# A change to a kernel

A Trainium2 kernel in raw Bass. Each change is traced through the code before it is run; then its result is given, and at the end why.

## The inputs

From the reference program:

~~~python
D_MODEL = 2048
BATCH = 1
SEQ = 256
DEPTH = 2
N_META = 16
CONF_W = 1024
CONF_K = 31
SC_W = 1024
SC_K = 3
AB_SIZES = (CONF_W, CONF_W, SC_W, SC_W, SC_W)
AB_IN = sum(AB_SIZES)
GLA_HEADS = 4
GLA_DK = 128
GLA_DV = 256
GLA_QK = GLA_HEADS * GLA_DK
GLA_V = GLA_HEADS * GLA_DV
GLA_RANK = 16
GLA_GATE_NORM = 16.0
GLA_CHUNK = 64
GLA_SIZES = (GLA_QK, GLA_QK, GLA_V, GLA_V, GLA_RANK)
RW_HEADS = 16
RW_N = 64
RW_W = RW_HEADS * RW_N
RW_DECAY_RANK = 64
RW_A_RANK = 64
RW_G_RANK = 128
RW_SIZES = (RW_W, RW_W, RW_W, RW_DECAY_RANK, RW_A_RANK, RW_G_RANK)
GLA_COLS = sum(GLA_SIZES)
RW_COLS = sum(RW_SIZES)
CD_IN = GLA_COLS + RW_COLS
RW_GN_EPS = 64e-5
D_FF = 5632
FFN_K = 3
EPS = 1e-6
LN_EPS = 1e-5
N_EVEN = (DEPTH + 1) // 2
N_ODD = DEPTH // 2
_first_inputs = first_inputs
_narrow_inputs = first_inputs
DEPTH_2 = 1
BRANCH_WIDTH = 1024
N_BRANCH = 3
A_HEADS = 8
A_KEY = 128
A_VAL = BRANCH_WIDTH // A_HEADS
A_FDIM = A_HEADS * A_KEY
A_CHUNK = 64
B_HEADS = 8
B_CONV = 4
def setup_inputs(seed=0):
    out = dict(first_inputs(seed))
    for name, value in second_inputs(seed + 1).items():
        if name != "x":
            out[name + "_2"] = value
    return out
def setup_inputs(seed=0):
    import zlib
    import numpy as np
    out = dict(_drawn_inputs(seed))
    spreads = {}
    factors = {'ssd_d_2': 64.0}
    for name, (base, spread) in spreads.items():
        noise = np.random.default_rng([zlib.crc32(name.encode()), seed]).standard_normal(out[name].shape)
        drawn = base * np.exp(spread * noise) if base else spread * noise
        out[name] = jnp.asarray(drawn.astype(out[name].dtype))
    for name, factor in factors.items():
        out[name] = (out[name] * factor).astype(out[name].dtype)
    return out
~~~

## The kernel

This version passes the check below. Parts that the changes do not touch are left out, as marked.

~~~python
import numpy as np
import concourse.bass as bass
from concourse import mybir
F32 = mybir.dt.float32
F32R = mybir.dt.float32r
I32 = mybir.dt.int32
ALU = mybir.AluOpType
ACT = mybir.ActivationFunctionType
P = 128
D = 2048
DK = D // P
META, SEQ = 16, 256
T = META + SEQ
TILES = [(0, META), (META, P), (META + P, P)]
CW = 1024 // P
CONF_K, SC_K, FFN_K, CONV_K = 31, 3, 3, 4
D_FF = 5632
FF = D_FF // P
FH = FF // 2
# ... lines 20 to 23 left out
GLA_COLS, GLA_GLR = 3088, 3072
DT_COL, GATE_COL = 8704, 8720
PART = 8
RING, SLOTS = 4, 4
# ... lines 28 to 32 left out
XBC = [8, 10, 0, 1, 2, 3, 9, 11, 4, 5, 6, 7]
BRANCHES = (2, 0, 1)
MIXED = 6
MIX = [(n, u) for n in BRANCHES for u in range(MIXED)] + [(n, u) for u in range(MIXED, DK) for n in BRANCHES]
# ... lines 37 to 41 left out
TWO = dict(dt=0, xbc=1, cz=13, f=21, q=29, i=37, bx=45, az=53, bz=61, mix=69)
# ... lines 43 to 60 left out
        self.n, self.jobs, self.base = n, jobs, 0
# ... lines 62 to 64 left out
        self.last = [max(v for v, x in enumerate(self.parts) if x[0] == u) for u in range(len(jobs))]
# ... lines 66 to 69 left out
def plan(a):
    def tiles(ap, first, per, kt=DK):
        view = ap.rearrange("(k p) n -> p k n", p=P)[:, 0:kt, :]
        return [(kt, P, lambda i, u=u: columns(view, first, i, per, u)) for u in range(per)]
    ab, cd, w2 = a["ab_w_in"][0], a["cd_w_in"][0], a["w_in_2"][0]
    ph = {}
    abv = ab.rearrange("(k p) n -> p k n", p=P)
    abo = a["ab_w_out"][0].rearrange("(k p) n -> p k n", p=P)
    jobs = [(DK, P, lambda i, c=first + P * t: abv[:, :, c:c + P]) for t in range(CW) for first in (1024, 0)]
# ... lines 79 to 82 left out
    def ffn(layer):
        for f in range(2):
            up = a["ffn_w_up"][layer]
            val, gate = tiles(up, f * FH * P, 2), tiles(up, D_FF + f * FH * P, 2)
# ... lines 87 to 89 left out
            jobs = []
# ... lines 91 to 100 left out
    jobs = [(DK, META, lambda i: cdv[:, :, GLA_GLR:GLA_COLS])]
# ... lines 102 to 114 left out
    jobs = [(DK, 16, lambda i: w2v[:, :, DT_COL:GATE_COL])] + [tile(7168 + P * t) for t in XBC]
# ... lines 116 to 119 left out
        jobs.append((CW, P, lambda i, u=u, n=n: wo[:, n * CW:(n + 1) * CW, u * P:(u + 1) * P]))
# ... lines 121 to 130 left out
def build(nc, a, out):
    ph = plan(a)
# ... lines 133 to 152 left out
    x2, _ = place("x2", [P, 2, DK, SEQ], F32R, x_off)
    x2_hi, x2_lo = x2[:, 0], x2[:, 1]
# ... lines 155 to 162 left out
    rw_mask, _ = place("rw_mask", [P, 4, P])
# ... lines 164 to 176 left out
    arena, arena_off = place("arena", [P, 20480])
    hid = [place(f"hid{n}", [P, 2, FH, w], F32R, arena_off)[0] for n, w in enumerate(HID_W)]
    hid_hi, hid_lo = ([buf[:, half] for buf in hid] for half in range(2))
    ps = nc.alloc_psum_tensor("ps", [P, 8, 512], F32)
    def view(buf, first, *shape):
        n = 1
        for s in shape:
            n *= s
        v = buf[:, first:first + n]
        if len(shape) == 1:
            return v
        names = "abcd"[:len(shape)]
        return v.rearrange(f"p ({' '.join(names)}) -> p {' '.join(names)}", **dict(zip(names, shape)))
# ... lines 190 to 196 left out
    sem = nc.alloc_semaphore
    loaded = [sem(f"loaded{r}") for r in range(RING)]
    rounded = sem("rounded")
    split = sem("split")
    multiplied = sem("multiplied")
    drained = [sem(f"drained{b}") for b in range(2)]
    met = sem("met")
    params_in, masks_made = sem("params_in"), sem("masks_made")
    rows_turned = sem("rows_turned")
    x_turned, x_kept = sem("x_turned"), sem("x_kept")
    norm_sq, norm_hi, norm_lo = ({n: sem(f"norm_{what}{n}") for n in which}
                                 for what, which in (("sq", (4, 5)), ("hi", (0, 1, 2, 3, 5)), ("lo", (0, 1, 2, 3, 5))))
    norm_sum, norm_std, norm_xn = sem("norm_sum"), sem("norm_std"), sem("norm_xn")
    hid_tap, hid_silu, hid_made = sem("hid_tap"), sem("hid_silu"), sem("hid_made")
    hid_hi_made, hid_lo_made = sem("hid_hi_made"), sem("hid_lo_made")
    side_in = sem("side_in")
    seg_made = sem("seg_made")
    padded = sem("padded")
    out_turned, out_kept, out_stored = sem("out_turned"), [sem(f"out_kept{b}") for b in range(2)], sem("out_stored")
    zeroed = sem("zeroed")
    def trio(name):
        return sem(f"{name}_vector"), sem(f"{name}_scalar"), sem(f"{name}_tensor")
    def meet(eng, name):
        eng.drain().then_inc(met, 1)
        eng.wait_ge(met, 4 * MEETINGS[name])
    def part_early(pe):
        pe.drain().then_inc(met, 1)
    passed = sem("passed")
    def settle(eng):
        eng.sem_inc(passed, 1)
# ... lines 227 to 253 left out
    def run_phase(eng, p, work, prepare, last=False):
# ... lines 255 to 268 left out
    def result_ready(eng, p, i, u):
        eng.wait_ge(multiplied, i * len(p.parts) + (p.base + p.last[u] + 1 + SLOTS))
    def product(b, slot_, k, w, mh, ml, first, end):
        cols_ = mh.shape[-1]
        acc, hi, low = ps[0:w, b, 0:cols_], w_hi[:, slot_, k, 0:w], w_lo[:, slot_, k, 0:w]
# ... lines 274 to 278 left out
        return nc.tensor.matmul(acc, low, mh, start=False, stop=end)
    def halves(b):
        return ps[:, b, 0:SEQ], ps[:, b, SEQ:2 * SEQ]
    def multiply_job(pe, p, i, u, b, moving, kt, w, start, stop):
        for v in range(p.first[u], p.last[u] + 1):
            j, (_, k0, n) = p.base + v, p.parts[v]
            pe.wait_ge(split, i * len(p.parts) + (j + RING + 1))
            for k in range(n):
                mh, ml = moving(k0 + k)
                first, end = start and k0 + k == 0, stop and k0 + k == kt - 1
                last = product(b, j % SLOTS, k, w, mh, ml, first, end)
            last.then_inc(multiplied, 1)
# ... lines 291 to 295 left out
    def bank(name, u):
        return (results[name][0] + u) % 2
    def bank_free(pe, name, i, u):
        first, per = results[name]
        pe.wait_ge(drained[bank(name, u)], i * (per // 2) + ((first + u) // 2 + 1))
    def result_out(eng, name, i, u):
        first, per = results[name]
        eng.wait_ge(drained[bank(name, u)], i * (per // 2) + ((first + u) // 2 + 2))
    def phases_out(eng, name):
        first = results[name][0]
        for b in range(2):
            eng.wait_ge(drained[b], (first - b + 1) // 2 + 1)
# ... lines 308 to 334 left out
    def stream_tensor(pe, name, operand, grain=1):
        p, at = ph[name], [0, 0]
        def upto(pos):
            v_to = min(int(pos), len(p.parts))
            k_to = int((pos - v_to) * p.parts[v_to][2] / grain) * grain if v_to < len(p.parts) else 0
            while at[0] < v_to or at[1] < k_to and at[0] == v_to:
# ... lines 341 to 348 left out
                last = product(bank(name, u), (p.base + v) % SLOTS, k, w, mh, ml, k0 + k == 0, k0 + k == kt - 1)
                if k == n - 1:
                    last.then_inc(multiplied, 1)
# ... lines 352 to 370 left out
    sq_made, sq_used, sq_summed = sem("sq_made"), [sem(f"sq_used{b}") for b in range(2)], sem("sq_summed")
    BEHIND = {"ab_out": 0, "down01": 1, "cd_out": 2, "down11": 3, "out": 4}
    def square_tile(act, name, i, u, per, c0):
        act.wait_ge(sq_used[u % 2], i * (per // 2) + (BEHIND[name] * (DK // 2) + u // 2 + 1))
        nc.scalar.activation(sq_tile[name][:, u % 2, c0:T], tile_of(h, u, i, per)[:, c0:T], ACT.Square).then_inc(sq_made, 1)
# ... lines 376 to 459 left out
    def ffn_vector(dve, layer, f):
# ... lines 461 to 467 left out
        def work(i, u):
# ... lines 469 to 471 left out
            dst, acc = (f_gate if is_gate else f_val), ps[:, bank(name, u), 0:w]
# ... lines 473 to 479 left out
            mm.then_inc(drained[bank(name, u)], 1)
# ... lines 481 to 490 left out
        def add(i, u):
            if u % 2:
# ... lines 493 to 499 left out
                mm.then_inc(drained[b], 1)
# ... lines 501 to 527 left out
    conv_made, s_made, s_hi_made, s_lo_made, a_lo_made = (sem(name) for name in ("conv_made", "s_made", "s_hi_made", "s_lo_made", "a_lo_made"))
    tap_made, tap_used = sem("tap_made"), sem("tap_used")
# ... lines 530 to 542 left out
    def ab_scalar(act):
        def work(u):
            kind_, t = ab_kind(u)
            acc, free = ps[:, bank("ab", u), 0:T], drained[bank("ab", u)]
            if kind_ == "g":
                result_ready(act, ph["ab"], 0, u)
                nc.scalar.activation(ab_sig[:, t], acc, ACT.Sigmoid).then_inc(free, 1)
            elif kind_ in "bc":
                result_ready(act, ph["ab"], 0, u)
                nc.scalar.activation((ab_sb if kind_ == "b" else ab_sc)[:, t], acc, ACT.Copy).then_inc(free, 1)
# ... lines 553 to 597 left out
    def ab_vector(dve):
        def work(u):
            kind_, t = ab_kind(u)
            acc, free = ps[:, bank("ab", u), 0:T], drained[bank("ab", u)]
            if kind_ in "vx":
                result_ready(dve, ph["ab"], 0, u)
                result_out(dve, "ab", 0, u - 1)
                dst, by = (ab_a[:, t, CONF_K - 1:], ab_sig[:, t]) if kind_ == "v" else (ab_s[:, t, SC_K - 1:], ab_sc[:, t])
                nc.vector.tensor_tensor(dst, acc, by, ALU.mult).then_inc(free, 1)
            elif kind_ in ("os", "oa"):
                result_ready(dve, ph["ab"], 0, u)
                nc.vector.tensor_tensor(h[:, t], acc, h[:, t], ALU.add).then_inc(free, 1)
        upto = stream(dve, "ab", split_part, work)
        def conv():
            first = 4 * (VECTOR_TILES[-1] + 1) + 0.2
            for t in range(CONF_K):
                yield first + t * (CONV_END - first) / CONF_K
                dve.drain()
                for tile in VECTOR_TILES:
                    wt, dst = col("ab_conf_dw", t * CW + tile), ab_conv[:, tile]
# ... lines 618 to 622 left out
        def shorts():
            for k in range(CW):
                dst = ab_sig[:, k]
                for t in range(SC_K):
# ... lines 627 to 631 left out
                    else:
                        nc.vector.scalar_tensor_tensor(out=dst, in0=ab_s[:, k, t:t + T], scalar=wt, in1=dst, op0=ALU.mult, op1=ALU.add)
                result_out(dve, "ab", 0, AB["s"] + 3 * k)
                dve.drain()
                nc.vector.tensor_tensor(ab_sb[:, k], ab_sb[:, k], dst, ALU.mult).then_inc(s_made, 1)
# ... lines 637 to 702 left out
    GLA_V = order("biased", "shifted", "summed", "ends", "q_ready", "k_ready", *[f"{st}{hd}" for hd in range(GLA_H) for st in ("masked", "chained")], "end")
# ... lines 704 to 708 left out
    def gla_vector(dve):
# ... lines 710 to 734 left out
        result_out(dve, "mid", 0, MID["q"] + 2)
        result_out(dve, "mid", 0, MID["q"] + 3)
# ... lines 737 to 772 left out
    def gla_scalar(act):
# ... lines 774 to 778 left out
        nc.scalar.activation(g_e, g_e, ACT.Exp, scale=-1.0)
# ... lines 780 to 783 left out
        act.wait_ge(gla_v, GLA_V["summed"])
        done(nc.scalar.activation(g_x, g_cum, ACT.Exp, scale=1.0 / GLA_NORM))
        yield 12
        nc.scalar.activation(g_e, g_cum, ACT.Exp, scale=-1.0 / GLA_NORM)
# ... lines 788 to 791 left out
        done(nc.scalar.activation(g_end, g_end, ACT.Exp, scale=1.0 / GLA_NORM))
# ... lines 793 to 810 left out
        done(nc.scalar.activation(g_x, g_x, ACT.Exp, scale=-0.5))
    def gla_tensor(pe):
# ... lines 813 to 815 left out
        result_out(pe, "mid", 0, MID["glr"])
# ... lines 817 to 819 left out
        for hd, at in enumerate(HEAD_AT):
# ... lines 821 to 823 left out
            for u in range(2):
                result_out(pe, "mid", 0, MID["v"] + 2 * hd + u)
# ... lines 826 to 861 left out
    class Lane:
        def __init__(self, n):
# ... lines 864 to 888 left out
            self.row_sem = sem(f"rw{n}_rows")
    lanes = [Lane(n) for n in range(2)]
    rws_s, RWS_S = sem("rws_scalar"), order("low")
# ... lines 892 to 899 left out
    BODY_T = order(*body_stages("x", "p2", "p4", "p8", "y8", "z1", "w", "gh", "fe"), "s6", "s7", "s8", "out", "sums", "squares", "gate")
# ... lines 901 to 904 left out
    BODY_AT = dict(x1=5.5, m1=5.84, y1=5.84, tok1=6.14, p21=6.14, p2_1=6.14, p41=6.84, p4_1=6.84, q41=6.84, p81=7.2, p8_1=7.4,
                  y41=7.2, y81=7.71, diag=7.2, y8_1=7.71, z11=7.71, z1_1=7.71, t161=7.71, w1=7.71, t321=7.71, gh1=7.93,
                  gh_1=7.93, fe1=7.93, fe_1=7.93, x2=8.84, m2=8.84, y2=8.84, tok2=9.49, p22=9.7, p2_2=9.7, p42=9.91, p4_2=10.64,
                  q42=9.91, p82=10.64, p8_2=10.83, y42=10.64, y82=10.83, y8_2=10.83, z12=11.22, z1_2=11.22, t162=11.22, w2=11.22,
                  t322=11.22, gh2=11.46, gh_2=11.46, fe2=11.46, fe_2=11.46, s6=12.63, s6_=12.63, s7=12.63, s7_=12.63, s8=12.78,
                  s8_=12.78, out=13.16, y=13.16, sums=13.76, centred=13.76, squared=14.01, squares=14.01, log=14.01, gate=17.21,
# ... lines 911 to 917 left out
    def edge_vector(dve, lane_n):
        L, mult, add, sub, n = lanes[lane_n], ALU.mult, ALU.add, ALU.subtract, META
        X, Y = L.b + 1, L.b + 2
        for q in range(PAIRS_RW // 2):
# ... lines 922 to 969 left out
            for hh in range(2):
                mm = nc.vector.tensor_tensor(L.mm[0:n, hh, :, 0:n], ps[0:n, X + hh, 0:4 * n].rearrange("p (a b) -> p a b", a=4),
                                             rw_mask[0:n, :, 0:n], mult)
# ... lines 973 to 993 left out
    def body_vector(dve, lane_n):
        L, mult, add, sub, n = lanes[lane_n], ALU.mult, ALU.add, ALU.subtract, P
        B = L.b
        for q in range(PAIRS_RW // 2):
# ... lines 998 to 1004 left out
            for tt in BODY_TILES:
# ... lines 1006 to 1012 left out
                for hh in range(2):
                    nc.vector.tensor_tensor(L.mm[:, hh], ps[:, B + hh].rearrange("p (a b) -> p a b", a=4), rw_mask[:], mult)
# ... lines 1015 to 1091 left out
            tensor("gate")
            done(nc.vector.tensor_tensor(yo, ps[:, B, 0:CD_W], yo, mult))
    def edge_scalar(act, lane_n):
        L, n = lanes[lane_n], META
        X, Y = L.b + 1, L.b + 2
        for q in range(PAIRS_RW // 2):
# ... lines 1098 to 1104 left out
            nc.scalar.activation(L.prev, ps[:, X, 0:T], ACT.Tanh, bias=half_w0[:, p:p + 1], scale=0.5)
            nc.scalar.activation(L.a, ps[:, Y, 0:T], ACT.Tanh, bias=half_a0[:, p:p + 1], scale=0.5)
# ... lines 1107 to 1259 left out
    def body_tensor(pe, lane_n):
        L, n = lanes[lane_n], P
        B = L.b
        for q in range(PAIRS_RW // 2):
# ... lines 1264 to 1396 left out
            yield at("gate")
            scalar("log")
            done(nc.tensor.matmul(ps[:, B, 0:CD_W], side[:, 1024 + p * P:1024 + (p + 1) * P], z_g[:, TAIL:], start=True, stop=True))
    cd_hi, cd_lo, z_tap = sem("cd_hi"), sem("cd_lo"), sem("z_tap")
# ... lines 1401 to 1407 left out
    def cd_scalar(act):
        for g in range(2 + PAIRS_RW):
            src, x = cat_source(g)
            yield cd_cat_at(g)
            if g == 0:
                result_ready(act, ph["mid"], 0, MID["o"] - 1)
                act.wait_ge(gla_v, GLA_V["end"])
            elif g >= 2:
# ... lines 1416 to 1431 left out
    def mid_scalar(act):
        keep = {"k": 4, "q": 0, "v": 8}
        def work(u):
            name, t = what(u)
            if name in ("o", "y"):
                if name == "y":
                    result_out(act, "mid", 0, u)
                    square_tile(act, "cd_out", 0, t, 2, TAIL)
                return
            result_ready(act, ph["mid"], 0, u)
            acc, free = ps[:, bank("mid", u), 0:T], drained[bank("mid", u)]
            if name == "glr":
                nc.scalar.activation(g_low, ps[0:META, bank("mid", u), 0:T], ACT.Copy).then_inc(free, 1)
            elif name == "go":
                nc.scalar.activation(zg[:, 16 + t], acc, ACT.Silu).then_inc(free, 1)
            elif name == "rw":
# ... lines 1448 to 1455 left out
                nc.scalar.activation(z, acc, ACT.Copy, scale=ommu[:, tile:tile + 1]).then_inc(z_tap, 1)
            else:
                nc.scalar.activation(zg[:, keep[name] + t], acc, ACT.Copy).then_inc(free, 1)
        upto = stream(act, "mid", round_part, work)
        def low():
            yield MID_PARTS["pairs"] + 0.5
            for u in range(2):
                result_out(act, "mid", 0, MID["rw"] + u)
            nc.scalar.activation(z_low[0:64], z_low[0:64], ACT.Tanh)
# ... lines 1465 to 1467 left out
    def mid_vector(dve):
        def work(u):
            name, t = what(u)
            acc, free = ps[:, bank("mid", u), :], drained[bank("mid", u)]
            if name == "rw":
                tile, z = mid_rw(t)
                dve.wait_ge(z_tap, t + 1)
                nc.vector.scalar_tensor_tensor(out=z[:, 1:], in0=acc[:, 0:T - 1], scalar=col("cd_rw_mu", tile), in1=z[:, 1:],
                                               op0=ALU.mult, op1=ALU.add).then_inc(free, 1)
                dve.drain()
            elif name in ("o", "y"):
                result_ready(dve, ph["mid"], 0, u)
                x = h[:, t, TAIL:]
                nc.vector.tensor_tensor(x, acc[:, 0:CD_W], x, ALU.add).then_inc(free, 1)
# ... lines 1482 to 1498 left out
    S2 = SEQ
    TOKT = S2 // P
    HALF = [slice(0, 4), slice(4, 8)]
    SLOT = 2048
    def slot(n, *shape):
        buf, first = (arena, n * SLOT) if n < 10 else (spare, 0)
        return view(buf, first, *(shape or (CW, S2)))
    def log1p_vector(dve, e, s, s2, acc, step=lambda: None):
# ... lines 1507 to 1513 left out
        nc.vector.memset(acc, 2.0 / 17)
        dve.drain()
        for n in range(15, 0, -2):
            step()
            nc.vector.tensor_tensor(acc, acc, s2, ALU.mult)
            dve.drain()
            nc.vector.tensor_scalar(acc, acc, 2.0 / n, None, ALU.add)
            dve.drain()
        nc.vector.tensor_tensor(acc, acc, s, ALU.mult)
        dve.drain()
    def kind(u):
        name = [n for n in TWO if TWO[n] <= u][-1]
        return name, u - TWO[name]
    NX, GROUPS, SH = 12, 2, 16
    PAIRS = CW // GROUPS
    ROUNDS = CW // 2
    c_x, c_z, o_c = view(arena, 4 * SLOT, NX, S2), slot(8), slot(6)
    c_dt, c_e, c_s, c_s2, c_log, c_cum, c_dec = (arena[0:SH, 9 * SLOT + 256 * n:9 * SLOT + 256 * n + 256] for n in range(7))
# ... lines 1532 to 1534 left out
    c_btok, c_cb = view(arena, 2 * SLOT, TOKT, P), view(arena, 2 * SLOT + 256, TOKT, P)
    c_xtok, c_xend = view(arena, 2 * SLOT + 512, 2, TOKT, P), view(arena, 2 * SLOT + 1024, 2, P)
    c_state, c_grow = view(arena, 2 * SLOT + 1280, 2, P), view(arena, 2 * SLOT + 1536, 4, P)
    c_tok = view(arena, 9 * SLOT + 1792, 3, TOKT, SH)
    c_sq, c_std = slot(9), view(spare, 0, GROUPS, S2)
    x_tap, x_silu, dt_kept = sem("x_tap"), sem("x_silu"), sem("dt_kept")
    ssd_v, ssd_s, ssd_t = trio("ssd")
    SSD_V = order("summed", "tok", *[f"{st}{n}" for n in range(ROUNDS)
                                     for st in (*(("cb",) if n == 0 else ()), "sel", "turned0_", "turned1_", "xend", "scores0_", "scores1_", "y",
                                                *(("cb",) if n == 1 else ()))], "gated0", "gated1", "o_c")
    SSD_S = order("dt_e", "to_end", *[f"{st}{n}" for n in range(ROUNDS) for st in ("decay0_", "decay1_", "state")], "cz", "squared", "rstd")
# ... lines 1546 to 1550 left out
    h_q, h_b, h_a, h_k, h_v, h_z = slot(0), slot(1), slot(3, NH2 * TOKT, P), slot(4), slot(7), slot(8)
# ... lines 1552 to 1554 left out
    h_vtok, h_ktok = view(arena, 5 * SLOT, HB * TOKT, P), view(arena, 5 * SLOT + 1024, HB, P)
    h_state = view(arena, 5 * SLOT + 1536, HB, P)
# ... lines 1557 to 1566 left out
    HH_S = order("vtok0", "out0", "squared0", "rstd0", "silu", "vtok1", "out1", "squared1", "rstd1")
# ... lines 1568 to 1572 left out
    l_xc, l_r, l_i, l_h, l_z = slot(9), slot(4), slot(1), slot(3), slot(10)
# ... lines 1574 to 1579 left out
    LRU_S = order("lambda", "gates0", "gates1", "a0", "a1", "silu")
    LRU_T = order("gates0", "gates1")
    CAT_AT = {n: (first, (second - first) // 4) for n, first, second in
              ((2, arena_off + 4 * SLOT * 2, arena_off + 4 * SLOT * 6), (0, arena_off, arena_off + 4 * SLOT * 8),
               (1, x_off + 8 * DK * SEQ, arena_off + 4 * SLOT * 9))}
    CAT_ALL = {n: nc.alloc_sbuf_tensor_at(f"cat{n}", [P, step + SLOT], F32R, offset=first) for n, (first, step) in CAT_AT.items()}
# ... lines 1586 to 1592 stand in the diff
            nc.scalar.activation(CAT_HI[n][:, t], CAT[n][:, t], ACT.Copy).then_inc(cat_hi_made, 1)
    def cat_low(dve, n):
# ... lines 1595 to 1615 stand in the diff
        def work(u):
            name, t = kind(u)
            acc = ps[:, bank("two", u), 0:S2]
# ... lines 1619 to 1628 stand in the diff
                nc.scalar.activation(c_dt, ps[0:SH, bank("two", u), 0:S2], ACT.Copy).then_inc(drained[bank("two", u)], 1)
                act.drain()
                nc.scalar.activation(c_e, c_dt, ACT.Abs, bias=small[:, 0:1])
                nc.scalar.activation(l_lam[:, 0], cols("rglru_lambda_2", CW), ACT.Abs)
                act.drain()
                nc.scalar.activation(c_e, c_e, ACT.Exp, scale=-1.0).then_inc(ssd_s, 1)
                nc.scalar.activation(l_lam[:, 0], l_lam[:, 0], ACT.Exp, scale=-1.0).then_inc(lru_s, 1)
            elif name == "xbc":
# ... lines 1637 to 1649 stand in the diff
        act.wait_ge(ssd_v, SSD_V["summed"])
        done(nc.scalar.activation(c_dec, c_dec, ACT.Exp))
        for n, at in enumerate(SSD_AT):
            upto(at + 2)
            for e in range(2):
                h2 = slice(2 * e, 2 * e + 2)
                act.wait_ge(ssd_v, SSD_V[f"turned{e}_{n}"])
                nc.scalar.activation(c_grow[:, h2], ps[:, 2 + e].rearrange("p (a b) -> p a b", b=S2)[:, :, P:], ACT.Exp)
                done(nc.scalar.activation(c_l[:, h2], c_l[:, h2], ACT.Exp))
            upto(at + 6)
# ... lines 1660 to 1665 stand in the diff
            act.wait_ge(ssd_v, SSD_V[f"gated{half}"])
            mm = nc.scalar.activation(c_sq[:, t], c_x[:, t], ACT.Square)
        done(mm)
        upto(SSD_END + 4)
        act.wait_ge(ssd_t, SSD_T["sums"])
        nc.scalar.activation(c_std, ps[:, 2, :].rearrange("p (a b) -> p a b", b=S2), ACT.Ln, bias=eps[:, 0:1], scale=1.0 / 512)
        act.drain()
        done(nc.scalar.activation(c_std, c_std, ACT.Exp, scale=-0.5))
# ... lines 1674 to 1679 stand in the diff
        done(mm)
        for half, t in enumerate(HALF):
            upto(HG_READY[1] + half)
            nc.scalar.activation(h_e[0][:, t], h_b[:, t], ACT.Abs)
        act.drain()
        for half, t in enumerate(HALF):
# ... lines 1686 to 1691 left out
        for n in range(2, STEPS + 2):
# ... lines 1693 to 1698 left out
            else:
                e, b = h_e[0][:, HALF[n % 2]], h_b[:, HALF[n % 2]]
# ... lines 1701 to 1703 left out
        for g, at in enumerate(HH_AT):
# ... lines 1705 to 1712 left out
            done(nc.scalar.activation(h_o[:, HALF[g]], ps[:, 6:8].rearrange("p a (b c) -> p (a b) c", c=S2), ACT.Copy))
            act.drain()
            done(nc.scalar.activation(h_sq[:, HALF[g]], h_o[:, HALF[g]], ACT.Square))
            upto(at + 7)
            act.wait_ge(hh_t, HH_T[f"sums{g}"])
            r = h_rstd[:, HALF[g]]
            nc.scalar.activation(r, ps[:, 2:4].rearrange("p a (b c) -> p (a b) c", c=S2), ACT.Ln, bias=eps[:, 0:1], scale=1.0 / P)
# ... lines 1720 to 1725 stand in the diff
        cat_high(act, 0)
        done = lambda ins: ins.then_inc(lru_s, 1)
        for half, t in enumerate(HALF):
            upto(LRU_AT + 1 + 3 * half)
            act.wait_ge(lru_t, LRU_T[f"gates{half}"])
            for first, dst, bias in ((2 + 4 * half, l_r, "rglru_ba_2"), (4 - 2 * half, l_i, "rglru_bx_2")):
                for k in range(4):
                    mm = nc.scalar.activation(dst[:, 4 * half + k], ps[:, first + k // 2, (k % 2) * S2:(k % 2 + 1) * S2], ACT.Sigmoid,
                                              bias=col(bias, 4 * half + k))
                if dst is l_r:
                    upto(LRU_AT + 2 + 3 * half)
            done(mm)
        for half, t in enumerate(HALF):
            upto(LRU_STEP[half])
            act.wait_ge(lru_v, LRU_V[f"log_a{half}"])
            nc.scalar.activation(l_i[:, t], l_r[:, t], ACT.Tanh)
# ... lines 1742 to 1749 left out
        for half, t in enumerate(HALF):
            upto(LRU_STEP[6 + half])
            nc.scalar.activation(l_u[:, t], l_u[:, t], ACT.Exp, scale=-0.5)
        act.drain()
        for half, t in enumerate(HALF):
            upto(LRU_STEP[8 + half])
# ... lines 1756 to 1761 stand in the diff
        act.wait_ge(lru_v, LRU_V["o_b"])
        cat_high(act, 1)
        upto(len(ph["two"].parts))
    def two_vector(dve):
        taps = {"xbc": (c_x, XBC, "ssd_conv_w_2", NX), "bx": (l_xc, range(CW), "rglru_conv_w_2", CW)}
        def work(u):
            name, t = kind(u)
            acc = ps[:, bank("two", u), 0:S2]
            if name in taps:
                buf, tiles, weight, n = taps[name]
                dst = buf[:, tiles[t]]
                dve.wait_ge(x_tap, t + 1 + (NX if name == "bx" else 0))
                for back in range(1, CONV_K):
                    mm = nc.vector.scalar_tensor_tensor(out=dst[:, back:], in0=acc[:, 0:S2 - back], scalar=col(weight, (3 - back) * n + tiles[t]),
                                                        in1=dst[:, back:], op0=ALU.mult, op1=ALU.add)
# ... lines 1777 to 1784 stand in the diff
        dve.wait_ge(ssd_s, SSD_S["dt_e"])
        dve.wait_ge(seg_made, 3)
        moved = [6]
        def step():
            moved[0] += 1
# ... lines 1790 to 1798 left out
        nc.vector.tensor_tensor_scan(c_cum, seg[0:SH, 0:S2], c_s, 0.0, ALU.mult, ALU.add)
# ... lines 1800 to 1813 left out
        def scores(g):
            dve.wait_ge(ssd_t, SSD_T[f"cb{g}"])
            nc.vector.tensor_copy(c_btok, ps[:, 7, 0:S2].rearrange("p (a b) -> p a b", b=P))
            done(nc.vector.tensor_tensor(c_cb, ps[:, 7, S2:2 * S2].rearrange("p (a b) -> p a b", b=P),
                                         le[:].unsqueeze(1).to_broadcast([P, TOKT, P]), ALU.mult))
        scores(0)
        for n, at in enumerate(SSD_AT):
# ... lines 1821 to 1823 left out
            for e in range(2):
                dve.wait_ge(ssd_t, SSD_T[f"turned{e}_{n}"])
                for hh in range(2):
                    for j in range(TOKT):
                        hd = 2 * tile + 2 * e + hh
                        mm = nc.vector.tensor_scalar(c_l[:, 2 * e + hh, j], ps[:, 2 + e, hh * S2 + j * P:hh * S2 + (j + 1) * P],
                                                     c_tok[:, 0, j, hd:hd + 1], 0.0, ALU.subtract, ALU.min)
                done(mm)
            for e in range(2):
                upto(at + 2 + e)
                for j in range(TOKT):
                    for hh in range(2):
                        c0, hd = e * S2 + j * P + 64 * hh, 2 * tile + 2 * e + hh
# ... lines 1837 to 1853 left out
            for e in range(2):
                mm = nc.vector.scalar_tensor_tensor(out=c_x[:, tile + e], in0=c_x[:, tile + e], scalar=dskip[:, tile + e:tile + e + 1],
                                                    in1=ps[:, 6, e * S2:(e + 1) * S2], op0=ALU.mult, op1=ALU.add)
# ... lines 1857 to 1860 left out
        dve.wait_ge(ssd_s, SSD_S["cz"])
        dve.drain()
        for half, t in enumerate(HALF):
            upto(SSD_END - 1 + half)
            done(nc.vector.tensor_tensor(c_x[:, t], c_x[:, t], c_z[:, t], ALU.mult))
# ... lines 1866 to 1872 left out
        for half, t in enumerate(HALF):
            upto(HG_READY[3] + 0.7 + half)
            dve.wait_ge(hg_s, HG_S[f"log{half}"])
            nc.vector.scalar_tensor_tensor(out=h_e[0][:, t], in0=h_b[:, t], scalar=0.0, in1=h_e[0][:, t], op0=ALU.min, op1=ALU.subtract)
            dve.drain()
            for k in range(t.start, t.stop):
                nc.vector.tensor_tensor_scan(h_b[:, k], seg[:, 0:S2], h_e[0][:, k], 0.0, ALU.mult, ALU.add)
# ... lines 1880 to 1886 left out
        for n in range(STEPS):
            upto(HG_AT[n])
            half = n % 2
            if n >= 2:
# ... lines 1891 to 1894 left out
                done(nc.vector.tensor_tensor(e[:, :, r], blocks(h_q, half, m)[:, :, r], e[:, :, r], ALU.mult))
            if n + 2 < STEPS:
                m = LEVELS[n // 2]
                b, e = blocks(h_b, half, m), blocks(h_e[(n // 2 + 1) % 2], half, m)
                done(nc.vector.tensor_tensor(e, b, b[:, :, m - 1:m].to_broadcast(list(b.shape)), ALU.subtract))
            else:
                e, b = h_e[0][:, HALF[half]], h_b[:, HALF[half]]
# ... lines 1902 to 1907 left out
        for half, t in enumerate(HALF):
            dve.wait_ge(hg_s, HG_S[f"e{STEPS + half}"])
            nc.vector.tensor_tensor(h_k[:, t, 0:P], h_k[:, t, 0:P], h_e[0][:, t, 0:P], ALU.mult)
            done(nc.vector.tensor_tensor(h_q[:, t, P:], h_q[:, t, P:], h_e[0][:, t, P:], ALU.mult))
# ... lines 1912 to 1921 left out
        for g, t in enumerate(HALF):
            upto(HH_AT[g] + 9 + g)
            dve.wait_ge(hh_s, HH_S["silu"])
            nc.vector.tensor_tensor(h_o[:, t], h_o[:, t], h_rstd[:, t], ALU.mult)
            dve.drain()
            for k in range(t.start, t.stop):
                mm = nc.vector.scalar_tensor_tensor(out=h_z[:, k], in0=h_o[:, k], scalar=col("hgrn_norm_w_2", k), in1=h_z[:, k],
# ... lines 1929 to 1933 left out
        for half, t in enumerate(HALF):
            upto(LRU_AT + 2 + 3 * half)
            dve.wait_ge(lru_s, LRU_S[f"gates{half}"])
            nc.vector.tensor_tensor(l_r[:, t], l_r[:, t], l_lam[:, 3, t].unsqueeze(2).to_broadcast([P, 4, S2]), ALU.mult)
# ... lines 1938 to 1951 left out
        dve.wait_ge(lru_s, LRU_S["silu"])
        done(nc.vector.tensor_tensor(l_z, l_h, l_z, ALU.mult))
        upto(LRU_STEP[11] + 3)
        cat_low(dve, 1)
        upto(len(ph["two"].parts))
    def two_tensor(pe):
        def operand(u, k):
            name, t = kind(u)
            if name == "mix" and t % 2:
# ... lines 1961 to 1969 stand in the diff
        upto(17)
        pe.wait_ge(ssd_s, SSD_S["to_end"])
        for n, src in enumerate((c_cum, c_dt, c_dec)):
            for j in range(TOKT):
                first = (n * TOKT + j) * SH
                mm = nc.tensor.transpose(ps[:, 5, first:first + SH], src[:, j * P:(j + 1) * P], ident[0:SH, 0:SH])
        done(mm)
        def scores(g):
            pe.wait_ge(x_silu, 2 if g == 0 else 8)
            for j in range(TOKT):
                cols_ = slice(j * P, (j + 1) * P)
                nc.tensor.transpose(ps[:, 7, cols_], c_x[:, 8 + g, cols_], ident[:])
                mm = nc.tensor.matmul(ps[:, 7, S2 + j * P:S2 + (j + 1) * P], c_x[:, 8 + g, cols_], c_x[:, 10 + g, cols_], start=True, stop=True)
            done(mm)
        scores(0)
        for n, at in enumerate(SSD_AT):
# ... lines 1986 to 1989 left out
            for e in range(2):
                for hh in range(2):
                    nc.tensor.matmul(ps[:, 2 + e, hh * S2:(hh + 1) * S2], c_sel[:, 2 * e + hh], c_cum, start=True, stop=True)
                for j in range(TOKT):
                    mm = nc.tensor.transpose(ps[:, 4, e * S2 + j * P:e * S2 + (j + 1) * P], c_x[:, tile + e, j * P:(j + 1) * P], ident[:])
# ... lines 1995 to 2004 left out
            for e in range(2):
                for hh in range(2):
                    rows = slice(64 * hh, 64 * hh + 64)
                    for j in range(TOKT):
                        acc = ps[rows, 6, e * S2 + j * P:e * S2 + (j + 1) * P]
                        mm = nc.tensor.matmul(acc, c_xtok[:, e, j, rows], c_l[:, 2 * e + hh, j], start=True, stop=(j == 0))
                        if j:
                            mm = nc.tensor.matmul(acc, c_state[:, e, rows], c_cq[:, 2 * e + hh], start=False, stop=True)
# ... lines 2013 to 2018 left out
        pe.wait_ge(ssd_s, SSD_S["squared"])
        for k in range(CW):
            mm = nc.tensor.matmul(ps[:, 2, (k // PAIRS) * S2:(k // PAIRS + 1) * S2], ones[:], c_sq[:, k], start=(k % PAIRS == 0), stop=(k % PAIRS == PAIRS - 1))
        done(mm)
        done = lambda ins: ins.then_inc(hg_t, 1)
        for n in range(STEPS):
# ... lines 2025 to 2030 stand in the diff
                left = right = h_e[n // 2 % 2]
            for b in range(8):
                k, c = 4 * (n % 2) + b // 2, slice(P * (b % 2), P * (b % 2) + P)
                mm = nc.tensor.matmul(ps[:, 2 + 2 * (n % 3) + b // 4, (b % 4) * P:(b % 4 + 1) * P], left[:, k, c], right[:, k, c], start=True, stop=True)
            done(mm)
        done = lambda ins: ins.then_inc(hh_t, 1)
        for g, at in enumerate(HH_AT):
# ... lines 2038 to 2041 left out
            for b in range(HB):
                k = HB * g + b
                for j in range(TOKT):
                    nc.tensor.transpose(ps[:, 2 + b // 2, ((b % 2) * 2 + j) * P:((b % 2) * 2 + j + 1) * P], h_v[:, k, j * P:(j + 1) * P], ident[:])
# ... lines 2046 to 2055 left out
            for b in range(HB):
                k = HB * g + b
                for j in range(TOKT):
                    acc = ps[:, 6 + b // 2, (b % 2) * S2 + j * P:(b % 2) * S2 + (j + 1) * P]
                    mm = nc.tensor.matmul(acc, h_vtok[:, 2 * b + j], h_a[:, 2 * k + j], start=True, stop=(j == 0))
                    if j:
                        mm = nc.tensor.matmul(acc, h_state[:, b], h_q[:, k, P:], start=False, stop=True)
# ... lines 2063 to 2065 left out
            for b in range(HB):
                mm = nc.tensor.matmul(ps[:, 2 + b // 2, (b % 2) * S2:(b % 2 + 1) * S2], ones[:], h_sq[:, HB * g + b], start=True, stop=True)
            done(mm)
        pe.wait_ge(side_in, 96)
        for half, t in enumerate(HALF):
# ... lines 2071 to 2075 left out
            for first, w in ((2 + 4 * half, wa), (4 - 2 * half, wx)):
                for k in range(4):
                    mm = nc.tensor.matmul(ps[:, first + k // 2, (k % 2) * S2:(k % 2 + 1) * S2], w[:, 4 * half + k], l_xc[:, 4 * half + k], start=True, stop=True)
            mm.then_inc(lru_t, 1)
        upto(len(ph["two"].parts))
# ... lines 2081 to 2084 left out
    d_turned, start_v, a_exp = sem("d_turned"), sem("start_vector"), sem("a_exp")
    input_in = [sem(f"input_in{half}") for half in range(2)]
# ... lines 2087 to 2097 left out
    def load_params(sp):
        def load(dst, src):
            sp.dma_start(dst, src).then_inc(params_in, 16)
# ... lines 2101 to 2111 left out
    x_squared, vec_made = sem("x_squared"), sem("vec_made")
# ... lines 2113 to 2204 left out
    def end_keep(eng, parity):
        for b in range(parity, 8, 2):
            eng.wait_ge(out_turned, b + 1)
            dst = stage_out[:, b // 4, (b % 4) * 512:(b % 4 + 1) * 512]
            if parity:
                nc.scalar.activation(dst, ps[:, (b + 4) % 8, :], ACT.Copy).then_inc(out_kept[1], 1)
            else:
                nc.vector.tensor_copy(dst, ps[:, (b + 4) % 8, :]).then_inc(out_kept[0], 1)
# ... lines 2213 to 2218 left out
    def triangle(pool, buf, block, sign, strict):
        n = P // block
        v = buf.rearrange("p (a b) -> p a b", b=block) if n > 1 else buf
        def keep(of_block, of_column, base, mult):
# ... lines 2223 to 2225 left out
        if n > 1:
            keep(-block, 0, 0, 1)
            keep(block, 0, block - 1, -1)
        if sign:
            keep(sign * block, sign, -strict, -sign)
# ... lines 2231 to 2236 left out
    def start_pool(pool):
        pool.sem_inc(split, RING)
        pool.sem_inc(multiplied, SLOTS)
        for b in range(2):
            pool.sem_inc(drained[b], 1)
# ... lines 2242 to 2250 left out
        nc.gpsimd.memset(rw_mask[:], 1.0)
# ... lines 2252 to 2257 left out
        for n in range(4):
            triangle(pool, rw_mask[:, n], RW_CHUNK, 1, 1 - n % 2)
# ... lines 2260 to 2271 left out
    def mid_pool(pool):
# ... lines 2273 to 2277 left out
        pool.wait_ge(gla_v, GLA_V["summed"])
# ... lines 2279 to 2303 left out
    with block:
# ... lines 2305 to 2310 left out
        def _(act):
# ... lines 2312 to 2327 left out
            norm_scalar(act, 5, META, True, after=4, hi=x2_hi)
# ... lines 2329 to 2333 left out
        def _(dve):
# ... lines 2335 to 2351 left out
            norm_vector(dve, 5, META, lambda k: col("norm_w_2", k), hi=x2_hi, lo=x2_lo)
            two_vector(dve)
            meet(dve, "out")
            norm_vector(dve, 6, META, lambda k: col("final_norm_w_2", k), lambda k: xn[:, k, 0:S2])
# ... lines 2356 to 2393 left out
def kernel(**inputs):
# ... lines 2395 to 2398 left out
    a = {name: nc.dram_tensor(name, v.shape, mybir.dt.from_np(v.dtype), kind="ExternalInput").ap() for name, v in arrays.items()}
    out = nc.dram_tensor("out", (1, SEQ, D), F32, kind="ExternalOutput").ap()
    build(nc, a, out)
    return run_bass_kernel_spmd(nc, [arrays], core_ids=[0]).results[0]["out"]
~~~

## The check

Each version is built for the chip and then run in the instruction-level simulator with its race detector on. The run must end, and the outputs must be finite and agree with the reference within bounds. A version can fail by a data race, a semaphore race, a deadlock, NaN or inf, wrong values, a read of memory that it has not written, or a refusal by the build. The simulator fills memory that was never written with NaN and refuses most reads of bytes that still belong to an earlier tile.

## Change 1, to the kernel above

~~~diff
--- before.py
+++ after.py
@@ -1586,7 +1586,16 @@
     CAT_BOTH = {n: bass.AP(buf, 0, [[CAT_AT[n][1] + SLOT, P], [CAT_AT[n][1], 2], [S2, CW], [1, S2]]) for n, buf in CAT_ALL.items()}
     CAT_HI, CAT_LO = ({n: both[:, half if n != 1 else 1 - half] for n, both in CAT_BOTH.items()} for half in range(2))
     CAT = {2: slot(6), 0: slot(8), 1: slot(10)}
-    gate = view(arena, 7 * SLOT, 4, S2)
+    gate, branch = view(arena, 7 * SLOT, 4, S2), rw_mask[:].rearrange("p (a b) c -> p a (b c)", b=2)
+    SUMMED = ("cz", "f", "q", "i", "az", "bz", "mix")
+    half_kept, gate_in, gate_made = sem("half_kept"), sem("gate_in"), sem("gate_made")
+    HALF_NO = {u: n + 1 for n, u in enumerate(u for u in range(len(ph["two"].jobs)) if kind(u)[0] in SUMMED)}
+    def first_half(act, u, dst):
+        result_ready(act, ph["two"], 0, u)
+        nc.scalar.activation(dst, halves(bank("two", u))[0], ACT.Copy).then_inc(half_kept, 1)
+    def second_half(dve, u, dst):
+        dve.wait_ge(half_kept, HALF_NO[u])
+        return nc.vector.tensor_tensor(dst, halves(bank("two", u))[1], dst, ALU.add).then_inc(drained[bank("two", u)], 1)
     cat_hi_made, cat_lo_made, summed = sem("cat_hi_made"), sem("cat_lo_made"), sem("summed")
     def cat_high(act, n):
         for t in HALF:
@@ -1595,21 +1604,26 @@
         for half, t in enumerate(HALF):
             dve.wait_ge(cat_hi_made, 2 * BRANCHES.index(n) + half + 1)
             nc.vector.tensor_tensor(CAT_LO[n][:, t], CAT[n][:, t], CAT_HI[n][:, t].bitcast(F32), ALU.subtract).then_inc(cat_lo_made, 1)
-    def gate_scalar(act, u, g):
-        result_ready(act, ph["two"], 0, u)
-        if g >= 4:
-            act.wait_ge(summed, g - 3)
-        nc.scalar.activation(gate[:, g % 4], ps[:, bank("two", u), 0:S2], ACT.Tanh, scale=0.5).then_inc(drained[bank("two", u)], 1)
+    def gate_scalar(act, g):
+        act.wait_ge(gate_in, g + 1)
+        nc.scalar.activation(gate[:, g % 4], gate[:, g % 4], ACT.Tanh, scale=0.5).then_inc(gate_made, 1)
+    def gate_vector(dve, u, g):
+        second_half(dve, u, gate[:, g % 4])
+        dve.drain().then_inc(gate_in, 1)
     def branch_vector(dve, u, g):
         x = h[:, MIX[g][1], META:]
-        result_ready(dve, ph["two"], 0, u)
-        result_out(dve, "two", 0, u - 1)
-        nc.vector.scalar_tensor_tensor(out=gate[:, g % 4], in0=gate[:, g % 4], scalar=1.0, in1=ps[:, bank("two", u), 0:S2],
-                                       op0=ALU.add, op1=ALU.mult).then_inc(drained[bank("two", u)], 1)
+        second_half(dve, u, branch[:, g % 2])
+        dve.wait_ge(gate_made, g + 1)
+        dve.drain()
+        nc.vector.scalar_tensor_tensor(out=gate[:, g % 4], in0=gate[:, g % 4], scalar=1.0, in1=branch[:, g % 2],
+                                       op0=ALU.add, op1=ALU.mult)
         dve.drain()
         nc.vector.scalar_tensor_tensor(out=x, in0=gate[:, g % 4], scalar=0.5, in1=x, op0=ALU.mult, op1=ALU.add).then_inc(summed, 1)
+    def both_out(eng, last):
+        result_out(eng, "two", 0, last - 1)
+        result_out(eng, "two", 0, last)
+    keep = {"cz": c_z, "f": h_b, "q": h_q, "i": h_v, "az": h_z, "bz": l_z}
     def two_scalar(act):
-        keep = {"cz": c_z, "f": h_b, "q": h_q, "i": h_v, "az": h_z, "bz": l_z}
         def silu(n):
             result_out(act, "two", 0, TWO["xbc"] + n)
             nc.scalar.activation(c_x[:, XBC[n]], c_x[:, XBC[n]], ACT.Silu, bias=col("ssd_conv_b_2", XBC[n])).then_inc(x_silu, 1)
@@ -1619,10 +1633,20 @@
             if name == "mix":
                 g = t // 2
                 if t % 2 == 0:
-                    gate_scalar(act, u, g)
-                elif MIX[g][0] == BRANCHES[-1]:
-                    act.wait_ge(summed, g + 1)
-                    square_tile(act, "out", 0, MIX[g][1], 2, META)
+                    if g >= 4:
+                        act.wait_ge(summed, g - 3)
+                    first_half(act, u, gate[:, g % 4])
+                else:
+                    gate_scalar(act, g)
+                    first_half(act, u, branch[:, g % 2])
+                    if MIX[g][0] == BRANCHES[-1]:
+                        act.wait_ge(summed, g + 1)
+                        square_tile(act, "out", 0, MIX[g][1], 2, META)
+                return
+            if name == "cz" and t == 0:
+                silu(NX - 1)
+            if name in keep:
+                first_half(act, u, keep[name][:, t])
                 return
             result_ready(act, ph["two"], 0, u)
             if name == "dt":
@@ -1637,13 +1661,9 @@
                 if t:
                     silu(t - 1)
                 nc.scalar.activation(c_x[:, XBC[t]], acc, ACT.Copy, scale=col("ssd_conv_w_2", 3 * NX + XBC[t])).then_inc(x_tap, 1)
-            elif name == "bx":
+            else:
                 nc.scalar.activation(l_xc[:, t], acc, ACT.Identity, scale=col("rglru_conv_w_2", 3 * CW + t),
                                      bias=col("rglru_conv_b_2", t)).then_inc(x_tap, 1)
-            else:
-                if name == "cz" and t == 0:
-                    silu(NX - 1)
-                nc.scalar.activation(keep[name][:, t], acc, ACT.Copy).then_inc(drained[bank("two", u)], 1)
         upto = stream(act, "two", round_part, work)
         done = lambda ins: ins.then_inc(ssd_s, 1)
         upto(16)
@@ -1660,6 +1680,7 @@
             act.wait_ge(ssd_t, SSD_T[f"state{n}"])
             done(nc.scalar.activation(c_state, ps[:, 5, 0:S2].rearrange("p (a b) -> p a b", b=P), ACT.Copy))
         upto(SSD_END - 2)
+        both_out(act, TWO["cz"] + CW - 1)
         done(nc.scalar.activation(c_z, c_z, ACT.Silu))
         upto(SSD_END + 1)
         for half, t in enumerate(HALF):
@@ -1674,6 +1695,7 @@
         done = lambda ins: ins.then_inc(hg_s, 1)
         upto(HG_READY[0])
         act.wait_ge(ssd_v, SSD_V["o_c"])
+        both_out(act, TWO["f"] + CW - 1)
         for half, t in enumerate(HALF):
             upto(HG_READY[0] + half)
             mm = nc.scalar.activation(h_k[:, t], h_b[:, t], ACT.Sigmoid, scale=-1.0)
@@ -1720,6 +1742,7 @@
             act.drain()
             done(nc.scalar.activation(r, r, ACT.Exp, scale=-0.5))
             if g == 0:
+                both_out(act, TWO["az"] + CW - 1)
                 done(nc.scalar.activation(h_z, h_z, ACT.Silu))
         upto(HH_AT[1] + 11)
         act.wait_ge(hh_v, HH_V["o_a1"])
@@ -1756,6 +1779,7 @@
             done(nc.scalar.activation(l_i[:, t], l_i[:, t], ACT.Sqrt, scale=-2.0))
         for half, t in enumerate(HALF):
             upto(LRU_STEP[10 + half])
+            both_out(act, TWO["bz"] + CW - 1)
             mm = nc.scalar.activation(l_z[:, t], l_z[:, t], ACT.Silu)
         done(mm)
         upto(LRU_STEP[11] + 2)
@@ -1777,8 +1801,10 @@
                     if back < CONV_K - 1:
                         dve.drain()
                 mm.then_inc(drained[bank("two", u)], 1)
-            elif name == "mix" and t % 2:
-                branch_vector(dve, u, t // 2)
+            elif name == "mix":
+                (branch_vector if t % 2 else gate_vector)(dve, u, t // 2)
+            elif name in keep:
+                second_half(dve, u, keep[name][:, t])
         upto = stream(dve, "two", split_part, work)
         done = lambda ins: ins.then_inc(ssd_v, 1)
         upto(3)
@@ -1961,9 +1987,11 @@
                 n = MIX[t // 2][0]
                 if k == 0 and t < 6 * MIXED:
                     pe.wait_ge(cat_lo_made, 2 * BRANCHES.index(n) + 2)
-                return CAT_HI[n][:, k], CAT_LO[n][:, k]
+                return CAT_HI[n][:, k], CAT_BOTH[n][:, :, k]
             if u == 0 and k % 4 == 0:
                 pe.wait_ge(norm_lo[5], k // 4 + 1)
+            if name in SUMMED:
+                return x2_hi[:, k, 0:S2], x2[:, :, k, 0:S2]
             return x2_hi[:, k, 0:S2], x2_lo[:, k, 0:S2]
         upto = stream_tensor(pe, "two", operand)
         done = lambda ins: ins.then_inc(ssd_t, 1)
@@ -2025,6 +2053,7 @@
             upto(HG_AT[n] + 2)
             if n < 2:
                 pe.wait_ge(hg_s, HG_S["k"])
+                both_out(pe, TWO["q"] + CW - 1)
                 left, right = h_k, h_q
             else:
                 pe.wait_ge(hg_v, HG_V[f"m{n}"])
~~~

### Trace

1. Hunks in order.
 - `branch` views `rw_mask` as [P, 2, 256]. New items are `SUMMED`, the semaphores `half_kept`, `gate_in`, `gate_made`, the table `HALF_NO`, and `first_half`/`second_half`.
 - `gate_scalar` now works in SBUF. `gate_vector` is new, `branch_vector` reads `branch`, `both_out` is new, and `keep` moves out.
 - `two_scalar` work: cz, f, q, i, az, bz and mix go through `first_half`.
 - `both_out` is added on ACT for cz, f, az and bz, and on PE for q.
 - `two_vector` work adds `second_half` for the kept results.
 - The PE operand gives a two-half moving operand [P, 2, 256] for summed jobs.

2. Operand shapes. `x2[:, :, k, 0:S2]` is [P, 2, 256], high then low. `CAT_BOTH[n][:, :, k]` is [P, 2, 256]; for n = 1 the order is low, high, because `CAT_HI` takes `half if n != 1 else 1 - half`. Does the swap matter? The last line of `product` adds `low × mh` to columns 0:256, and the reader adds 0:256 to 256:512, so the sum is w_hi·hi + w_hi·lo + w_low·hi either way. Width is 512 fp32 columns, exactly one 2 KiB bank. The lines of `product` that issue the w_hi matmuls are left out. `halves`, present before the change, splits a bank the same way, but their handling of a 3-D `ml` cannot be read.

3. Accumulation bits. If the w_hi matmul starts over all 512 columns, the later `start=False` matmul adds on columns 0:256 only, where bits are set. The Trainium skill's PSUM page says a start clears its whole bank × quadrants; results use only banks 0 and 1, while the printed SSD, HG, HH and LRU work uses banks 2 to 7.

4. Count of `half_kept`. `TWO` has dt = 0, xbc = 1..12, cz = 13..20, f 21..28, q 29..36, i 37..44, bx 45..52, az 53..60, bz 61..68, mix from 69. `HALF_NO[13]` = 1, `HALF_NO[44]` = 32, `HALF_NO[53]` = 33 (bx skipped), `HALF_NO[69]` = 49. ACT increments once per such job in the same order. Only ACT increments it.

5. Bank handover. ACT waits `multiplied`, reads columns 0:256, and increments `half_kept`. DVE waits for it, then reads 256:512 and increments `drained`. The two readers never overlap in a bank, and each job still gives exactly one `drained` increment, so all `result_out` and `bank_free` values stand. The in-place add has one PSUM and one SBUF input, which VectorE may take.

6. ACT work order. dt, xbc and bx are the only names that reach the tail, so the new `else` is bx alone. `silu(NX - 1)` still runs at u = 13 before that job's drain; it waits on xbc 11, which DVE drains independently.

7. Readers of kept tiles used to rely on ACT's copies alone. Could ACT still owe `first_half(28)` there and stop for ever? In the passing code PE reads `h_q` behind the `k` increment, which follows `upto(HG_READY[0] + 1)`; likely ACT has copied u = 36 by then. Job 28 lies eight jobs earlier, more than one part, so it is behind the wait.

8. q on PE: `both_out(pe, 36)` after the `k` wait. The `k` increment already required job 36 multiplied and copied by ACT. DVE needs only its own turn; it also splits the weight parts that PE consumes, so its stream keeps pace. DVE's later reads of `h_q` at n ≥ 2 lie behind its own increments and waits in the step chain; lines 1891 to 1894 are left out.

9. i has no added wait. PE transposes `h_v` at `HH_AT[g]`; lines 2038 to 2041, where its wait would be, are left out. By then PE should be past `bank_free` of jobs two beyond 43 and 44, which needs DVE's drains of both. `HH_AT` is not printed, so this is likely rather than shown.

10. az: ACT waits for DVE's job 60 after `upto(at + 7)`. DVE waits for `silu` only after `upto(HH_AT[g] + 9 + g)`, beyond that position, so its add comes first. bz: `both_out(act, 68)` stands at `LRU_STEP[10]`, before Silu; DVE's wait on `silu` is later. h_b is read by DVE after `log`, which follows ACT's wait.

11. Mix, g = 0: ACT copies u = 69 into gate[0]; DVE adds, drains, `gate_in` = 1. At u = 70 ACT waits 1, takes Tanh, `gate_made` = 1, and copies into branch[0]. DVE adds, waits 1, drains, multiplies, drains, and updates h with `summed` = 1. g = 4: ACT waits `summed` ≥ 1 before overwriting gate[0]. Last, g = 47: it waits 44, and gate[3] was released by g = 43.

12. Does branch[g % 2] get overwritten while g − 2 is read? ACT passes `gate_in` ≥ g + 1 first, and that comes from a DVE drain after the whole of `branch_vector` g − 1. It is safe. For the last branch ACT waits `summed` g + 1 only after both its copies, so there is no circle.

13. `rw_mask` reuse. Its printed readers are `edge_vector` and `body_vector`, before `two_vector`. It is fp32 with 512 elements per partition, matching 2 × 256, and (b c) is contiguous.

14. LRU overlap with mix. ACT's `upto(LRU_AT + 2 + 3 * half)` between the sigmoids may meet a `gate_in` wait. DVE reaches the same position before it waits for `gates`, so the even job's add has been issued. The exact work lags are in unprinted lines.

15. Weighing: no printed line fails. The riskiest access is PE's read of `h_v`, then the unprinted stream lags; the `bank_free` waits on `drained`, now incremented by `second_half`, probably close the first. The version is forecast to pass.

Verdict before the run: it passes the check (chance of passing: 82 in 100).

### Result

The version passed the check. It also gave the right result on a Trainium2 chip.

## Why change 1 passed

A near version failed with a data race:

~~~text
RaceCondition: Single-core race (core 0)
WRITE(arena_80) without proper synchronization with prior op READ(arena_80) which is Pool instruction #314, but this WRITE is only synchronized with Pool instructions through #311.
Prior Instruction I-28537 :  PL TensorTensor wait:S[sq_made]>=R[Pool_tmp_28534] out=[dt.float32@arena_80_set+15960:[[20480, 128], [1, 256]]] in=[dt.float32@arena_80_set+15960:[[20480, 128], [1, 256]], dt.float32@arena_80_set+15416:[[20480, 128], [1, 256]]] op=AluOpType.add  update:S[sq_used0]++1
[cut]
~~~

From that version to this one:

~~~diff
--- before.py
+++ after.py
@@ -1587,5 +1587,5 @@
     CAT_HI, CAT_LO = ({n: both[:, half if n != 1 else 1 - half] for n, both in CAT_BOTH.items()} for half in range(2))
     CAT = {2: slot(6), 0: slot(8), 1: slot(10)}
-    gate, branch = view(arena, 7 * SLOT, 4, S2), view(arena, 7 * SLOT + 1024, 2, S2)
+    gate, branch = view(arena, 7 * SLOT, 4, S2), rw_mask[:].rearrange("p (a b) c -> p a (b c)", b=2)
     SUMMED = ("cz", "f", "q", "i", "az", "bz", "mix")
     half_kept, gate_in, gate_made = sem("half_kept"), sem("gate_in"), sem("gate_made")
~~~

The easiest place to break was the scratch tile `branch`: it needs 512 floats that nothing else uses during the mix jobs. The passing line takes them from `rw_mask`, a separate [P, 4, P] buffer. Its printed DVE readers are in `edge_vector` and `body_vector`. ACT's first write to `branch` follows `act.wait_ge(gate_in, g + 1)`, fed by a later DVE drain.

The near version used `view(arena, 7 * SLOT + 1024, 2, S2)`, floats 15360 to 15871. The message's Pool add reads 256 floats at 15416, that is 15416 to 15671, which lie in both `branch` tiles. It waits on `sq_made` and raises `sq_used0`, so it sums a tile of squares. It is likely one written by `square_tile(act, "out", ...)`, since the width matches `META:T`. The message does not name the writer; likely it is `first_half(act, u, branch[:, g % 2])`. That path waits on `multiplied` and `gate_in`. In the printed code Pool raises `multiplied` only once, in `start_pool`, and never raises `gate_in`, and by the message neither wait orders the write after this Pool read.

The rule comes from the message: a write must be ordered after an earlier read of the same bytes by another engine. The four `gate` tiles end at 15360, short of 15416. The pass and the chip result agree.

The trace in hindsight. The forecast was right, but only partly for the deciding reason. Step 13 looked at the right buffer: `rw_mask` has 512 floats and its printed readers come earlier. It did not name the wait that orders ACT after them, though step 12 quotes the `gate_in` bound that does. No step asked whether the mix scratch could meet the Pool's tiles of squares, and the last step named `h_v` as the riskiest access.

Step 2 rested partly on the left-out lines of `product`, step 8 on left-out lines for later `h_q` reads, step 9 on a guess about `HH_AT`, and step 14 on unprinted lags. The result settles these doubts for this version.

To carry over. When a change adds scratch inside a shared arena, list every engine still reading those floats in that phase, Pool's running sums included. When it borrows a dead buffer instead, find the wait that puts the first new write after the last old read.
